# A change to a kernel

A Trainium2 kernel in Tile for eight cores. Each change is traced through the code before it is run; then its result is given, and at the end why.

## The inputs

From the reference program:

~~~python
D_MODEL = 1024
BATCH = 1
SEQ = 1024
DEPTH = 1
CHUNK = 64
EPS = 1e-6
CONV_CH = D_MODEL
CONV_WIDTH = 31
SGU_CH = D_MODEL
SGU_GROUPS = 8
SGU_GROUP_CH = SGU_CH // SGU_GROUPS
SGU_BLOCK = 128
IN_WIDTH = 2 * CONV_CH + 2 * SGU_CH + 2 * D_MODEL
PEER_HEADS = 8
PEER_N_KEYS = 128
PEER_N_EXPERTS = PEER_N_KEYS * PEER_N_KEYS
PEER_TOPK = 16
PEER_D_KEY = 256
PEER_D_HALF = PEER_D_KEY // 2
PEER_TOKEN_BLOCK = 128
kernel_name = "hybrid_conv_sgu_peer_adaln_block"
_drawn_inputs = setup_float32
def setup_float32(seed: int = 0) -> dict:
    key = jax.random.key(0)
    ks = jax.random.split(key, 24)
    f32 = jnp.float32
    L, D = DEPTH, D_MODEL
    def nrm(k, shape, scale):
        return jax.random.normal(k, shape, f32) * scale
    return {
        "x": nrm(ks[0], (BATCH, SEQ, D), 1.0),
        "c": nrm(ks[1], (BATCH, D), 1.0),
        "w_ada": nrm(ks[2], (L, D, 6 * D), 0.5 * D ** -0.5),
        "b_ada": nrm(ks[3], (L, 6 * D), 0.01),
        "g_norm1": 1.0 + nrm(ks[4], (L, D), 0.02),
        "w_in": nrm(ks[5], (L, D, IN_WIDTH), D ** -0.5),
        "conv_dw_w": nrm(ks[6], (L, CONV_WIDTH, CONV_CH), CONV_WIDTH ** -0.5),
        "conv_dw_b": nrm(ks[7], (L, CONV_CH), 0.01),
        "conv_ln_g": 1.0 + nrm(ks[8], (L, CONV_CH), 0.02),
        "conv_ln_b": nrm(ks[9], (L, CONV_CH), 0.01),
        "w_conv_out": nrm(ks[10], (L, CONV_CH, D), CONV_CH ** -0.5),
        "sgu_ln_g": 1.0 + nrm(ks[11], (L, SGU_CH), 0.02),
        "sgu_ln_b": nrm(ks[12], (L, SGU_CH), 0.01),
        "w_spatial": nrm(ks[13], (L, SGU_GROUPS, SGU_BLOCK, SGU_BLOCK), SGU_BLOCK ** -0.5),
        "b_spatial": 1.0 + nrm(ks[14], (L, SGU_GROUPS, SGU_BLOCK), 0.02),
        "w_sgu_out": nrm(ks[15], (L, SGU_CH, D), SGU_CH ** -0.5),
        "w_out": nrm(ks[16], (L, D, D), D ** -0.5),
        "g_norm2": 1.0 + nrm(ks[17], (L, D), 0.02),
        "w_query": nrm(ks[18], (L, D, PEER_HEADS * PEER_D_KEY), D ** -0.5),
        "sub_keys": nrm(ks[19], (L, PEER_HEADS, 2, PEER_N_KEYS, PEER_D_HALF), PEER_D_HALF ** -0.5),
        "expert_u": nrm(ks[20], (L, PEER_N_EXPERTS, D), D ** -0.5),
        "expert_v": nrm(ks[21], (L, PEER_N_EXPERTS, D), 1.0),
        "g_final": 1.0 + nrm(ks[22], (D,), 0.02),
    }
def setup_float32(seed=0):
    import zlib
    import numpy as np
    out = dict(_drawn_inputs(seed))
    spreads = {}
    factors = {'g_norm1': 3.98,
     'conv_dw_b': 64.0,
     'conv_ln_g': 200.0,
     'conv_ln_b': 200.0,
     'sgu_ln_g': 99.017,
     'sgu_ln_b': 200.0,
     'b_spatial': 85.835,
     'g_final': 22.046,
     'g_norm2': 46.895}
    for name, (base, spread) in spreads.items():
        noise = np.random.default_rng([zlib.crc32(name.encode()), seed]).standard_normal(out[name].shape)
        drawn = base * np.exp(spread * noise) if base else spread * noise
        out[name] = jnp.asarray(drawn.astype(out[name].dtype))
    for name, factor in factors.items():
        out[name] = (out[name] * factor).astype(out[name].dtype)
    return out
def setup_inputs():
    return {k: jnp.asarray(v).astype(jnp.bfloat16) for k, v in setup_float32(0).items()}
~~~

## The kernel

This version passes the check below. Parts that the changes do not touch are left out, as marked.

~~~python
from concourse import mybir
import concourse.bass as bass
from concourse.masks import make_identity
from concourse.kernels.custom_comms.mesh import tile_mesh_einops_device
BF = mybir.dt.bfloat16
F32 = mybir.dt.float32
U32 = mybir.dt.uint32
ALU = mybir.AluOpType
ACT = mybir.ActivationFunctionType
AX = mybir.AxisListType
EIGHT = ("core_a", "core_b", "hbm")
GROUPS = [list(range(8))]
EPS = 1e-6
DVE_TAPS = 19
ND = 128
PT = 32
PIECES = ND // PT
GT = 7
GS = 9
SPANS = ((0, 32), (32, 32), (64, 32), (96, 16), (112, 16))
def input_shard_spec():
    return {
        "w_ada": (None, None, EIGHT),
        "b_ada": (None, EIGHT),
        "conv_dw_w": (None, None, EIGHT),
        "conv_dw_b": (None, EIGHT),
        "expert_u": (None, EIGHT, None),
        "expert_v": (None, EIGHT, None),
    }
def kernel(tc, ins, outs):
    nc = tc.nc
    V, S, T = nc.vector, nc.scalar, nc.tensor
    pid = nc.sync.partition_id()
    def a2a(out, in_, pattern):
        tile_mesh_einops_device(tc, out, in_, rearrange=pattern, replica_groups=GROUPS)
    def gather(out, in_, pattern):
        tile_mesh_einops_device(tc, out, in_, repeat=pattern, replica_groups=GROUPS)
    with tc.sbuf_pool(name="sb", bufs=1) as pool, tc.psum_pool(name="ps", bufs=1) as pp, \
            tc.manual_schedule(engines={mybir.EngineType.PE, mybir.EngineType.SP, mybir.EngineType.DVE, mybir.EngineType.Activation, mybir.EngineType.Pool}):
        def t2(shape, dtype=BF, name="t2"):
            return pool.tile(shape, dtype, name=name, tag="t2k", bufs=8)
        def t4(shape, dtype=F32, name="t4"):
            return pool.tile(shape, dtype, name=name, tag="t4k", bufs=4)
        def mm(shape, dtype=F32, name="mm"):
            return pp.tile(shape, dtype, name=name, tag="mm", bufs=6)
        def sm(shape, dtype=F32, name="sm"):
            return pp.tile(shape, dtype, name=name, tag="sm", bufs=2)
        def keep(shape, dtype, name):
            return pool.tile(shape, dtype, name=name)
        ident = keep([128, 128], BF, "ident")
        make_identity(nc, ident[:])
        ones = keep([128, 128], BF, "ones")
        nc.gpsimd.memset(ones[:], 1.0 / 1024)
        onef = keep([128, 128], F32, "onef")
        nc.gpsimd.memset(onef[:], 1.0)
        jiota = keep([128, 128], U32, "jiota")
        nc.gpsimd.iota(jiota[:], pattern=[[1, 128]], base=0, channel_multiplier=0)
        mhalf = keep([128, 4], F32, "mhalf")
        nc.gpsimd.memset(mhalf[:], -0.5)
        def rsqrt(out, in_, scale=1.0):
            n, f = out.shape
            V.tensor_scalar(out=out, in0=in_, scalar1=scale, scalar2=EPS, op0=ALU.mult, op1=ALU.add)
            nc.gpsimd.tensor_tensor(out=out, in0=out, in1=mhalf[0:n, 0:f], op=ALU.pow)
        cr = keep([24, 128], BF, "cr")
        vr = keep([80, 128], BF, "vr")
        issued = []
        DEP = mybir.DependencyInfo(mybir.DependencyClass.Sync, mybir.DependencyReason.DATA)
        def load(out, in_, after=None):
            d = nc.sync.dma_start(out=out, in_=in_)
            if after is not None:
                tc.add_manual_dep(d.ins, after.ins.name, DEP, reason="keep the exchange's path free")
            if len(issued) >= 4:
                tc.add_manual_dep(d.ins, issued[-4].ins.name, DEP, reason="pace the loads")
            issued.append(d)
        def rows(eng, tile_, dst, ap, n):
            eng.dma_start(out=tile_[dst:dst + n, :], in_=ap.rearrange("o (r c) -> (o r) c", c=128))
        rows(nc.sync, cr, 0, ins["c"][:, :], 8)
        rows(S, cr, 8, ins["b_ada"][:, :], 6)
        rows(S, cr, 14, ins["g_norm1"][:, :], 8)
        xt = pool.tile([128, 8, 1024], BF, name="xt", tag="s16a")
        for i in range(4):
            nc.sync.dma_start(out=xt[:, i, :], in_=ins["x"][0, i * 128:(i + 1) * 128, :])
        wada = pool.tile([128, 8, 768], BF, name="wada", tag="wada")
        wav = ins["w_ada"][0].rearrange("(k p) c -> p k c", p=128)
        for q in range(4):
            nc.sync.dma_start(out=wada[:, 2 * q:2 * q + 2, :], in_=wav[:, 2 * q:2 * q + 2, :])
        win = pool.tile([128, 6, 8, 128], BF, name="win", tag="gr0")
        wiv = ins["w_in"][0].rearrange("(k p) (s g c) -> p s k g c", p=128, s=6, g=8)
        def load_win(s_, eng_load):
            eng_load(win[:, s_], wiv[:, s_, :, bass.ds(pid, 1), :].rearrange("p k o c -> p k (o c)"))
        for s_ in (1, 0):
            load_win(s_, lambda o, i: nc.sync.dma_start(out=o, in_=i))
        nc.sync.dma_start(out=vr[0:31, :], in_=ins["conv_dw_w"][0])
        rows(nc.sync, vr, 31, ins["conv_dw_b"][:, :], 1)
        rows(nc.sync, vr, 32, ins["conv_ln_g"][:, :], 8)
        rows(nc.sync, vr, 40, ins["conv_ln_b"][:, :], 8)
        rows(nc.sync, vr, 48, ins["g_norm2"][:, :], 8)
        nc.sync.dma_start(out=vr[56:64, :], in_=ins["g_final"].rearrange("(r c) -> r c", c=128))
        UT = pool.tile([128, 8, 2048], BF, name="UT", tag="s32u")
        sgu = pool.tile([128, 6, 1024], BF, name="sgu", tag="s32q")
# ... lines 101 to 108 left out
        S.activation(out=th[:], in_=vc[:, 0:8], func=ACT.Tanh, scale=0.5)
        cs = keep([128, 8], F32, "cs")
        V.scalar_tensor_tensor(out=cs[:], in0=th[:], scalar=1.0, in1=vc[:, 0:8], op0=ALU.add, op1=ALU.mult)
        c2 = keep([128, 8, 2], BF, "c2")
        V.tensor_scalar(out=c2[:, :, 0], in0=cs[:], scalar1=0.5, scalar2=None, op0=ALU.mult)
        V.scalar_tensor_tensor(out=c2[:, :, 1], in0=cs[:], scalar=0.5, in1=c2[:, :, 0], op0=ALU.mult, op1=ALU.subtract)
        ssq = keep([128, 8], F32, "ssq")
        rr = keep([128, 8], F32, "rr")
        def stats(hf):
            for i in range(4 * hf, 4 * hf + 4):
                junk = UT[:, i, 0:1024]
                if i % 2 == 0:
                    S.activation(out=junk, in_=xt[:, i, :], func=ACT.Square, accum_out=ssq[:, i:i + 1])
                else:
                    V.scalar_tensor_tensor(out=junk, in0=xt[:, i, :], scalar=1.0, in1=xt[:, i, :],
                                           op0=ALU.mult, op1=ALU.mult, accum_out=ssq[:, i:i + 1])
            cl = slice(4 * hf, 4 * hf + 4)
            rsqrt(rr[:, cl], ssq[:, cl], 1.0 / 1024)
        def diag(hf):
            for i in range(4 * hf, 4 * hf + 4):
                if i % 2:
                    S.activation(out=dr[:, i, :], in_=ident[:], func=ACT.Copy, scale=rr[:, i:i + 1])
                else:
                    V.tensor_scalar(out=dr[:, i, :], in0=ident[:], scalar1=rr[:, i:i + 1], scalar2=None, op0=ALU.mult)
        nT = pool.tile([128, 8, 1024], BF, name="nT", tag="s16b")
        def xhat_mm(hf, k):
            ps = mm([128, 512], name="xps")
            for i in range(4):
                T.matmul(ps[:, i * 128:(i + 1) * 128], lhsT=xt[:, 4 * hf + i, k * 128:(k + 1) * 128],
                         rhs=dr[:, 4 * hf + i, :], start=True, stop=True)
            return ps
        def xhat_out(hf, k, ps):
            dst = nT[:, k, hf * 512:(hf + 1) * 512]
            if k % 2 == 0:
                S.activation(out=dst, in_=ps[:], func=ACT.Identity, scale=sc1[:, k:k + 1], bias=modT[:, k:k + 1])
            else:
                V.tensor_scalar(out=dst, in0=ps[:], scalar1=sc1[:, k:k + 1], scalar2=modT[:, k:k + 1],
                                op0=ALU.mult, op1=ALU.add)
        stats(0)
        diag(0)
        early = [xhat_mm(0, k) for k in range(6)]
        mps = sm([128, 2, 6, 2], name="mps")
        for g, ks in ((0, range(6)), (1, range(6, 8))):
            for j in range(6):
                for k in ks:
                    T.matmul(mps[:, g, j, :], lhsT=wada[:, k, j * 128:(j + 1) * 128], rhs=c2[:, k, :],
                             start=(k == ks[0]), stop=(k == ks[-1]))
        modl = keep([128, 6], F32, "modl")
        V.tensor_reduce(out=modl[:], in_=mps[:].rearrange("p g j h -> p j g h"), axis=AX.XY, op=ALU.add)
        modb = keep([128, 6], F32, "modb")
        V.tensor_tensor(out=modb[:], in0=modl[:], in1=vc[:, 8:14], op=ALU.add)
        for i in range(4, 8):
            V.tensor_copy(xt[:, i, 0:6], modb[:])
        for i in range(4, 8):
            load(xt[:, i, :], ins["x"][0, i * 128:(i + 1) * 128, :])
        for s_ in (3, 2):
            load_win(s_, load)
        load(wsr[:], ins["w_spatial"][0].rearrange("g i j -> i g j"))
        load(gB, ins["sgu_ln_g"][0:1, :].partition_broadcast(128))
        load(bB, ins["sgu_ln_b"][0:1, :].partition_broadcast(128))
        load(bsB, ins["b_spatial"].rearrange("o g i -> o (g i)").partition_broadcast(128))
        load(xo, ins["x"][0, bass.ds(pid * 128, 128), :])
        for s_ in (4, 5):
            load_win(s_, load)
        uring = pool.tile([128, 6, 1024], BF, name="uring", tag="wada")
        uraw = []
        def load_u(n):
            for i in range(len(uraw), min(len(uraw) + n, done_u[0] + 6, 16)):
                u_ = uring[:, i % 6, :]
                load(u_, ins["expert_u"][0, i * 128:(i + 1) * 128, :])
                uraw.append(u_)
        done_u = [0]
        def u_transposes(n, pick=lambda i: True):
            for i in range(done_u[0], min(done_u[0] + n, 16)):
                load_u(i + 1 - len(uraw) if i >= len(uraw) else 0)
                ps = sm([128, 8, 128], BF, name="ups")
                for k in range(8):
                    T.transpose(ps[:, k, :], uraw[i][:, k * 128:(k + 1) * 128], ident[:])
                if pick(i):
                    S.activation(out=UT[:, :, i * 128:(i + 1) * 128], in_=ps[:], func=ACT.Copy)
                else:
                    V.tensor_copy(UT[:, :, i * 128:(i + 1) * 128], ps[:])
                done_u[0] += 1
                load_u(1)
        load_u(6)
        wcs = pool.tile([128, 2, 8, 1024], BF, name="wcs", tag="s32w")
        wsv = ins["w_sgu_out"][0].rearrange("(k p) c -> p k c", p=128)
        wcv = ins["w_conv_out"][0].rearrange("(k p) c -> p k c", p=128)
        modT = keep([128, 48], F32, "modT")
        gather(modT[:].rearrange("p (r j) -> p r j", r=8), modb[:], "R p j -> S p R j")
        sc1 = keep([128, 8], F32, "sc1")
        V.scalar_tensor_tensor(out=sc1[:], in0=modT[:, 8:16], scalar=1.0, in1=vc[:, 14:22], op0=ALU.add, op1=ALU.mult)
        g1h = keep([128, 8], F32, "g1h")
        sc2 = keep([128, 8], F32, "sc2")
        zp = t4([128, 30 + 1024], BF, name="zp")
        nc.gpsimd.memset(zp[:, 0:30], 0.0)
        def pT(s_, hf):
            ps = mm([128, 512], name="pps")
            for k in range(8):
                T.matmul(ps[:], lhsT=win[:, s_, k, :], rhs=nT[:, k, hf * 512:(hf + 1) * 512], start=(k == 0), stop=(k == 7))
            return ps
        def zhalf(hf):
            pg = pT(1, hf)
            tg = t2([128, 512], F32, name="tg")
            S.activation(out=tg[:], in_=pg[:], func=ACT.Tanh, scale=0.5)
            pv = pT(0, hf)
            V.scalar_tensor_tensor(out=zp[:, 30 + hf * 512:30 + (hf + 1) * 512], in0=tg[:], scalar=1.0, in1=pv[:],
                                   op0=ALU.add, op1=ALU.mult)
        acc = t4([128, 1024], F32, name="acc")
        first = 31 - DVE_TAPS
        def dve_taps(pairs):
            for hf, k in pairs:
                ah = acc[:, hf * 512:(hf + 1) * 512]
                src = zp[:, k + hf * 512:k + hf * 512 + 512]
                if k == first:
                    V.tensor_scalar(out=ah, in0=src, scalar1=dwh[:, k:k + 1], scalar2=dwb, op0=ALU.mult, op1=ALU.add)
                else:
                    V.scalar_tensor_tensor(out=ah, in0=src, scalar=dwh[:, k:k + 1], in1=ah, op0=ALU.mult, op1=ALU.add)
# ... lines 227 to 235 left out
        V.tensor_scalar(out=dwh[:], in0=vt[:, 0:31], scalar1=0.5, scalar2=None, op0=ALU.mult)
        dwb, lng, lnb, gn2, gfin = vt[:, 31:32], vt[:, 32:40], vt[:, 40:48], vt[:, 48:56], vt[:, 56:64]
# ... lines 238 to 242 left out
        V.tensor_scalar(out=g1h[:], in0=modT[:, 16:24], scalar1=0.5, scalar2=None, op0=ALU.mult)
        V.scalar_tensor_tensor(out=sc2[:], in0=modT[:, 32:40], scalar=1.0, in1=gn2, op0=ALU.add, op1=ALU.mult)
# ... lines 245 to 266 left out
        def conv_mm(hf):
            ps = mm([128, 512], name="cps")
            for k in range(first):
                T.matmul(ps[:], lhsT=dg[:, k, :], rhs=zp[:, k + hf * 512:k + hf * 512 + 512], start=(k == 0), stop=(k == first - 1))
            return ps
        zs = t2([128, 8, 128], name="zs")
        def conv_out(hf, ps):
            V.tensor_tensor(out=zs[:].rearrange("p a b -> p (a b)")[:, hf * 512:(hf + 1) * 512], in0=ps[:],
                            in1=acc[:, hf * 512:(hf + 1) * 512], op=ALU.add)
# ... lines 276 to 285 left out
        V.bn_aggr(out=mv[:], in_=st6[:])
# ... lines 287 to 291 left out
        V.tensor_scalar(out=vh[:], in0=vflat, scalar1=mv[:, 0:1], scalar2=vrs[:], op0=ALU.subtract, op1=ALU.mult)
        V.tensor_tensor(out=vh[:], in0=vh[:], in1=gB, op=ALU.mult)
        vl = t2([128, 1024], name="vl")
        V.tensor_tensor(out=vl[:], in0=vh[:], in1=bB, op=ALU.add)
# ... lines 296 to 299 left out
        S.activation(out=wsT[:], in_=wps[:], func=ACT.Copy)
# ... lines 301 to 304 left out
        S.activation(out=xoT[:], in_=xps[:], func=ACT.Copy)
# ... lines 306 to 309 left out
        gs_ = pool.tile([128, 8, 2, 128], BF, name="gs_", tag="t4k", bufs=4)
# ... lines 311 to 319 left out
        gr = pool.tile([128, 8, 2, 128], BF, name="gr", tag="t4k", bufs=4)
# ... lines 321 to 338 left out
        V.tensor_tensor(out=zq[:, 4:8, :], in0=zr[:, 4:8, :], in1=zr[:, 4:8, :], op=ALU.mult)
        load_u(6)
        wo = pool.tile([128, 8, 1024], BF, name="wo", tag="s16a")
# ... lines 342 to 346 left out
        wq = pool.tile([128, 8, 2048], BF, name="wq", tag="s32q")
# ... lines 348 to 356 left out
        V.scalar_tensor_tensor(out=var[:], in0=mu[:, 0:1], scalar=-1.0, in1=mu[:, 0:1], op0=ALU.mult, op1=ALU.mult)
        V.tensor_tensor(out=var[:], in0=var[:], in1=mu[:, 1:2], op=ALU.add)
        V.tensor_scalar(out=var[:], in0=var[:], scalar1=0.0, scalar2=None, op0=ALU.max)
# ... lines 360 to 362 left out
        V.tensor_scalar(out=dz[:, 0, :], in0=identf[:], scalar1=mu[:, 0:1], scalar2=rs[:], op0=ALU.mult, op1=ALU.mult)
        V.tensor_scalar(out=dz[:, 1, :], in0=identf[:], scalar1=rs[:], scalar2=None, op0=ALU.mult)
        mb = t4([128, 8, 128], F32, name="mb")
        def proj(q, w, src):
            ps = mm([128, 4, 128], name="prj")
            for i in range(4):
                for k in range(8):
                    T.matmul(ps[:, i, :], lhsT=w[:, k, (4 * q + i) * 128:(4 * q + i + 1) * 128], rhs=src[:, k, :],
                             start=(k == 0), stop=(k == 7))
            return ps
# ... lines 373 to 391 left out
        for q in range(2):
            ps = proj(q, wcs[:, 0], z2)
            tm = t2([128, 4, 128], F32, name="tm")
            V.scalar_tensor_tensor(out=tm[:], in0=gr[:, 4 * q:4 * q + 4, 0, :], scalar=1.0, in1=ps[:], op0=ALU.add, op1=ALU.mult)
            V.tensor_tensor(out=mg[:, 4 * q:4 * q + 4, :], in0=tm[:], in1=mb[:, 4 * q:4 * q + 4, :], op=ALU.add)
        for q in range(8):
            load(wq[:, q], wqv[:, q])
        u_transposes(2)
        hT = keep([128, 8, 128], F32, "hT")
        hq = t2([128, 8, 128], name="hq")
        for q in range(2):
            ps = proj(q, wo[:], mg)
            for i in range(4):
                k = 4 * q + i
                V.scalar_tensor_tensor(out=hT[:, k, :], in0=ps[:, i, :], scalar=g1h[:, k:k + 1], in1=xoT[:, k, :],
                                       op0=ALU.mult, op1=ALU.add)
            S.activation(out=hq[:, 4 * q:4 * q + 4, :], in_=hT[:, 4 * q:4 * q + 4, :], func=ACT.Square)
        u_transposes(16, lambda i: i % 2 == 0)
        rps = mm([128, 1], name="rps")
        for k in range(8):
            T.matmul(rps[:], lhsT=hq[:, k, :], rhs=ones[:, 0:1], start=(k == 0), stop=(k == 7))
# ... lines 413 to 415 left out
        rsqrt(r2[:], r2s[:])
        dn = t2([128, 128], F32, name="dn")
        V.tensor_scalar(out=dn[:], in0=identf[:], scalar1=r2[:], scalar2=None, op0=ALU.mult)
        skT = t4([128, 16, 128], BF, name="skT")
        def sk_transposes(q):
            ps = sm([128, 8, 128], BF, name="skps")
            for i in range(8):
                T.transpose(ps[:, i, :], skr[:, 8 * q + i, :], ident[:])
            return ps
        sk0 = sk_transposes(0)
        S.activation(out=skT[:, 0:8, :], in_=sk0[:], func=ACT.Copy)
        nps = mm([128, 128], name="nps")
        T.matmul(nps[:], lhsT=onef[:], rhs=dn[:], start=True, stop=True)
        sk1 = sk_transposes(1)
        n2f = t4([128, 8, 128], F32, name="n2f")
        n2 = t2([128, 8, 128], name="n2")
        for q in range(4):
            kk = slice(2 * q, 2 * q + 2)
            V.tensor_tensor(out=n2f[:, kk, :], in0=hT[:, kk, :], in1=nps[:].unsqueeze(1).to_broadcast([128, 2, 128]), op=ALU.mult)
            for k in (2 * q, 2 * q + 1):
                if k < 6:
                    S.activation(out=n2[:, k, :], in_=n2f[:, k, :], func=ACT.Identity, scale=sc2[:, k:k + 1], bias=modT[:, 24 + k:25 + k])
                else:
                    V.tensor_scalar(out=n2[:, k, :], in0=n2f[:, k, :], scalar1=sc2[:, k:k + 1], scalar2=modT[:, 24 + k:25 + k],
                                    op0=ALU.mult, op1=ALU.add)
        V.tensor_copy(skT[:, 8:16, :], sk1[:])
        n2a = pool.tile([128, 8, 8, 128], BF, name="n2a", tag="s16b")
        gather(n2a[:].rearrange("p r k t -> p r (k t)"), n2[:].rearrange("p k t -> p (k t)"), "R p f -> S p R f")
        key = pool.tile([128, 16, 128], U32, name="key", tag="s16a")
        keyf = key[:].bitcast(F32)
        def scores(q, qT):
            ss = mm([128, 4, 128], name="scps")
            for i in range(4):
                T.matmul(ss[:, i, :], lhsT=qT[:, i, :], rhs=skT[:, 4 * q + i, :], start=True, stop=True)
            V.scalar_tensor_tensor(out=key[:, 4 * q:4 * q + 4, :], in0=ss[:].bitcast(U32), scalar=0xFFFFFF80,
                                   in1=jiota[:].unsqueeze(1).to_broadcast([128, 4, 128]),
                                   op0=ALU.bitwise_and, op1=ALU.bitwise_or)
            cs_ = range(4 * q, 4 * q + 4)
            for c in cs_:
                V.max(out=tv[:, c, 0:8], in_=keyf[:, c, :])
            for c in cs_:
                V.match_replace(out=keyf[:, c, :], in_to_replace=tv[:, c, 0:8], in_values=keyf[:, c, :], imm_value=-3.0e38)
            for c in cs_:
                V.max(out=tv[:, c, 8:16], in_=keyf[:, c, :])
        topk = pool.tile([128, 2400], U32, name="topk", tag="gr0")
        used = [0]
        def carve(a, b, dtype):
            n = a * b
            ap = topk[:, used[0]:used[0] + n]
            used[0] += n
            if dtype != U32:
                ap = ap.bitcast(dtype)
            return ap.rearrange("p (a b) -> p a b", a=a)
        tv = carve(16, 16, F32)
        pend = None
        for q in range(4):
            ps = mm([128, 4, 128], name="qps")
            for i in range(4):
                c = 4 * q + i
                for k in range(8):
                    T.matmul(ps[:, i, :], lhsT=wq[:, k, c * 128:(c + 1) * 128], rhs=n2[:, k, :], start=(k == 0), stop=(k == 7))
            if pend is not None:
                scores(q - 1, pend)
            qT = t2([128, 4, 128], name="qT")
            S.activation(out=qT[:], in_=ps[:], func=ACT.Copy)
            pend = qT
        Vt = pool.tile([128, 16, 1024], BF, name="Vt", tag="s32q")
        vv = ins["expert_v"][0].rearrange("(i p) d -> p i d", p=128)
        for q in range(8):
            load(Vt[:, 2 * q:2 * q + 2, :], vv[:, 2 * q:2 * q + 2, :])
        ga = pool.tile([128, 16, 8, ND], BF, name="ga", tag="s32w")
        def phase_a(st):
            i, th_ = divmod(st, 2)
            ps = mm([128, 4, ND], name="aps")
            for k in range(8):
                T.matmul(ps[:], lhsT=UT[:, k, i * 128:(i + 1) * 128], rhs=n2a[:, 4 * th_:4 * th_ + 4, k, 0:ND],
                         start=(k == 0), stop=(k == 7))
            S.activation(out=ga[:, i, 4 * th_:4 * th_ + 4, :], in_=ps[:], func=ACT.Gelu_apprx_tanh)
        phase_a(0)
        scores(3, pend)
        for st in range(1, GT):
            phase_a(st)
        tvu = tv.bitcast(U32)
        ix = carve(16, 16, U32)
        V.tensor_scalar(out=ix, in0=tvu, scalar1=127, scalar2=None, op0=ALU.bitwise_and)
        val = carve(16, 16, U32)
        V.tensor_scalar(out=val, in0=tvu, scalar1=0xFFFFFF80, scalar2=None, op0=ALU.bitwise_and)
        ixh = carve(8, 16, U32)
        ixv = ix.rearrange("p (h two) j -> p h two j", two=2)
        valv = val.bitcast(F32).rearrange("p (h two) j -> p h two j", two=2)
        V.tensor_scalar(out=ixh, in0=ixv[:, :, 0, :], scalar1=7, scalar2=None, op0=ALU.logical_shift_left)
        cand = carve(8, 50, F32)
        ce = carve(8, 50, U32)
        def candidates(out, first_, second, op):
            off = 0
            for a, nb in ((0, 16), (1, 8), (2, 5), (3, 4), (4, 3)):
                V.tensor_tensor(out=out[:, :, off:off + nb], in0=first_[:, :, a:a + 1].to_broadcast([128, 8, nb]),
                                in1=second[:, :, 0:nb], op=op)
                off += nb
            for a in (5, 6, 7):
                V.tensor_tensor(out=out[:, :, off:off + 2], in0=first_[:, :, a:a + 1].to_broadcast([128, 8, 2]),
                                in1=second[:, :, 0:2], op=op)
                off += 2
            V.tensor_tensor(out=out[:, :, off:off + 8], in0=first_[:, :, 8:16],
                            in1=second[:, :, 0:1].to_broadcast([128, 8, 8]), op=op)
        candidates(cand, valv[:, :, 0, :], valv[:, :, 1, :], ALU.add)
        candidates(ce, ixh, ixv[:, :, 1, :], ALU.bitwise_or)
        m1 = keep([128, 8], F32, "m1")
        V.tensor_scalar(out=m1[:], in0=cand[:, :, 0], scalar1=1.0, scalar2=None, op0=ALU.add)
        V.tensor_tensor(out=cand, in0=cand, in1=m1[:].unsqueeze(2).to_broadcast([128, 8, 50]), op=ALU.subtract)
        V.scalar_tensor_tensor(out=ce, in0=cand.bitcast(U32), scalar=0xFFFFC000, in1=ce,
                               op0=ALU.bitwise_and, op1=ALU.bitwise_or)
        cef = ce.bitcast(F32)
# ... lines 529 to 533 left out
        for h in range(8):
            V.max(out=kv[:, h, 8:16], in_=cef[:, h, :])
        kvu = kv.bitcast(U32)
        d2 = carve(8, 16, U32)
        V.tensor_scalar(out=d2, in0=kvu, scalar1=0xFFFFC000, scalar2=None, op0=ALU.bitwise_and)
        e1 = carve(8, 16, U32)
        V.tensor_scalar(out=e1, in0=kvu, scalar1=0x3F80, scalar2=7, op0=ALU.bitwise_and, op1=ALU.logical_shift_right)
        e2 = carve(8, 16, U32)
        V.tensor_scalar(out=e2, in0=kvu, scalar1=127, scalar2=None, op0=ALU.bitwise_and)
        trio = keep([128, 3, 128], BF, "trio")
        V.tensor_copy(trio[:, 0, :], e1.rearrange("p h j -> p (h j)"))
        V.tensor_copy(trio[:, 1, :], e2.rearrange("p h j -> p (h j)"))
        ex = carve(8, 16, F32)
        S.activation(out=ex, in_=d2.bitcast(F32), func=ACT.Exp, bias=1.0)
        esum = keep([128, 8], F32, "esum")
        V.tensor_reduce(out=esum[:], in_=ex, axis=AX.X, op=ALU.add)
        einv = keep([128, 8], F32, "einv")
        V.reciprocal(einv[:], esum[:])
        V.tensor_tensor(out=trio[:, 2, :].rearrange("p (h j) -> p h j", h=8), in0=ex,
                        in1=einv[:].unsqueeze(2).to_broadcast([128, 8, 16]), op=ALU.mult)
        iot = t2([128, 128, 8], name="iot")
        nc.gpsimd.iota(iot[:], pattern=[[1, 128], [0, 8]], base=0, channel_multiplier=0, allow_small_or_imprecise_dtypes=True)
        for st in range(GT, GS):
            phase_a(st)
        tps = sm([128, 3, 128], BF, name="tps")
        for i in range(3):
            T.transpose(tps[:, i, :], trio[:, i, :], ident[:])
        triT = keep([128, 3, 128], BF, "triT")
        V.tensor_copy(triT[:], tps[:])
        gt_early = pool.tile([128, 2, 8, 16, PT], BF, name="gt_early", tag="gr0")
        Gr, Gsend = [gt_early[:, 0], gt_early[:, 1]], []
        def send_g(p, dst):
            a2a(dst.rearrange("p r i t -> p r (i t)"), Gsend[p][:].rearrange("p (s i) t -> p s (i t)", s=8), "R p S f -> S p R f")
        def one_hots(ch):
            t0 = ch * 8
            oa = t2([128, 128, 8], name="oa")
            ob = t2([128, 128, 8], name="ob")
            def bc(r):
                return triT[:, r, t0:t0 + 8].unsqueeze(1).to_broadcast([128, 128, 8])
            V.tensor_tensor(out=oa[:], in0=iot[:], in1=bc(0), op=ALU.is_equal)
            V.tensor_tensor(out=ob[:], in0=iot[:], in1=bc(1), op=ALU.is_equal)
            V.tensor_tensor(out=ob[:], in0=ob[:], in1=bc(2), op=ALU.mult)
            return oa, ob
        def gate_chunk(ch, oa, ob):
            p, c0 = divmod(ch, PT // 8)
            if c0 == 0:
                Gsend.append(pool.tile([128, 128, PT], BF, name="Gs", tag="wada" if p % 2 else "s16a"))
            for q in range(2):
                ps = mm([128, 4, 128], name="gps")
                for t in range(4):
                    T.matmul(ps[:, t, :], lhsT=ob[:, :, q * 4 + t], rhs=oa[:, :, q * 4 + t], start=True, stop=True)
                l0 = c0 * 8 + q * 4
                S.activation(out=Gsend[p][:, :, l0:l0 + 4], in_=ps[:].rearrange("p t j -> p j t"), func=ACT.Copy)
            if c0 == PT // 8 - 1 and p < 2:
                send_g(p, Gr[p])
        def gate_mult(p, i):
            t0, n = SPANS[p]
            V.tensor_tensor(out=ga[:, i, :, t0:t0 + n], in0=ga[:, i, :, t0:t0 + n],
                            in1=Gr[t0 // PT][:, :, i, t0 % PT:t0 % PT + n], op=ALU.mult)
        NCH = ND // 8
        oh = {}
        for ch in range(2):
            oh[ch] = one_hots(ch)
        for st in range(GS, 32):
            phase_a(st)
            ch = st - GS - 1
            if 0 <= ch < NCH:
                gate_chunk(ch, *oh.pop(ch))
                if ch + 2 < NCH:
                    oh[ch + 2] = one_hots(ch + 2)
            if ch >= NCH:
                for i in range(2 * (ch - NCH), 2 * (ch - NCH) + 2):
                    gate_mult(0, i)
        post = pool.tile([128, 16384], BF, name="post", tag="s32u")
        for p in range(2, PIECES):
            Gr.append(post[:, (p - 2) * 4096:(p - 1) * 4096].rearrange("p (r i t) -> p r i t", r=8, i=16))
            send_g(p, Gr[p])
        done_m = 2 * (32 - GS - 1 - NCH)
        for i in range(done_m, 16):
            gate_mult(0, i)
        fin_state = {}
        def receive(p, half):
            t0, n = SPANS[p]
            yr = t2([128, 8, 4, n], name="yr")
            a2a(yr[:].rearrange("p r k t -> p r (k t)"), ysend(p, half).rearrange("p s k t -> p s (k t)"), "R p S f -> S p R f")
            if half == 0:
                fin_state[p] = (pool.tile([128, 8, PT], BF, name="hg", bufs=2)[:, :, 0:n], pool.tile([128, 8, PT], BF, name="fq", bufs=2)[:, :, 0:n])
            hg, fq = fin_state[p]
            ks = slice(4 * half, 4 * half + 4)
            bc = [128, 4, n]
            ysum = pool.tile([128, 4, PT], F32, name="ysum", bufs=2)[:, :, 0:n]
            if p == len(SPANS) - 1 and half:
                rp = mm(bc, name="rp")
                for r in range(8):
                    T.matmul(rp[:], lhsT=ident[:], rhs=yr[:, r], start=(r == 0), stop=(r == 7))
                src = rp[:]
            else:
                V.tensor_reduce(out=ysum, in_=yr[:].rearrange("p r k t -> p k t r"), axis=AX.X, op=ALU.add)
                src = ysum
            V.tensor_tensor(out=ysum, in0=src, in1=modT[:, 40 + 4 * half:44 + 4 * half].unsqueeze(2).to_broadcast(bc), op=ALU.mult)
            V.tensor_tensor(out=ysum, in0=ysum, in1=hT[:, ks, t0:t0 + n], op=ALU.add)
            S.activation(out=fq[:, ks, :], in_=ysum, func=ACT.Square)
            V.tensor_tensor(out=hg[:, ks, :], in0=ysum, in1=gfin[:, ks].unsqueeze(2).to_broadcast(bc), op=ALU.mult)
        def ysend(p, half):
            t0, n = SPANS[p]
            o = 8192 + t0 * 64 + half * 32 * n
            return post[:, o:o + 32 * n].rearrange("p (s k t) -> p s k t", s=8, k=4)
        def norm(p):
            hg, fq = fin_state[p]
            n = SPANS[p][1]
            fps = sm([n, 1], name="fps")
            for k in range(8):
                T.matmul(fps[:], lhsT=fq[:, k, :], rhs=ones[:, 0:1], start=(k == 0), stop=(k == 7))
            fs = pool.tile([PT, 1], F32, name="fs", bufs=2)[0:n]
            V.tensor_copy(fs, fps[:])
            fr = pool.tile([PT, 1], F32, name="fr", bufs=2)[0:n]
            rsqrt(fr, fs)
            ops_ = sm([n, 8, 128], BF, name="ops_")
            for k in range(8):
                T.transpose(ops_[:, k, :], hg[:, k, :], ident[:])
            fin_state[p] = (ops_, fr)
        def finish(p):
            ops_, fr = fin_state[p]
            t0, n = SPANS[p]
            fin = t2([PT, 1024], name="fin")[0:n]
            V.tensor_scalar(out=fin[:, 0:640], in0=ops_[:, 0:5, :].rearrange("p k d -> p (k d)"), scalar1=fr, scalar2=None, op0=ALU.mult)
            S.activation(out=fin[:, 640:1024], in_=ops_[:, 5:8, :].rearrange("p k d -> p (k d)"), func=ACT.Copy, scale=fr)
            fa = pool.tile([PT, 8, 1024], BF, name="fa", tag="s16b")[0:n]
            gather(fa, fin, "R p f -> S p R f")
            nc.sync.dma_start(out=outs[0][0].rearrange("(r t) d -> t r d", r=8)[t0:t0 + n], in_=fa)
        NP = len(SPANS)
        for p, (t0, n) in enumerate(SPANS):
            for k in range(8):
                ps = mm([128, 8, n], name="yps")
                for i in range(16):
                    T.matmul(ps[:], lhsT=Vt[:, i, k * 128:(k + 1) * 128], rhs=ga[:, i, :, t0:t0 + n], start=(i == 0), stop=(i == 15))
                S.activation(out=ysend(p, k // 4)[:, :, k % 4, :], in_=ps[:], func=ACT.Copy)
                if k == 0 and p + 1 < NP:
                    for i in range(16):
                        gate_mult(p + 1, i)
                late = 3 if n < PT else 0
                if p and k == 1 + late:
                    norm(p - 1)
                if p and k == 2 + late:
                    finish(p - 1)
                if k % 4 == 3:
                    receive(p, k // 4)
        norm(NP - 1)
        finish(NP - 1)
~~~

## The check

Each version is built for the chip and then run in the instruction-level simulator with its race detector on. The run must end, and the outputs must be finite and agree with the reference within bounds. A version can fail by a data race, a semaphore race, a deadlock, NaN or inf, wrong values, a read of memory that it has not written, or a refusal by the build. The simulator fills memory that was never written with NaN and refuses most reads of bytes that still belong to an earlier tile. Tile gives a tile its slot at its first write; tiles of one tag take their slots in the order in which the code first writes them, while other ready work may be reordered; a deadlock over slots is found when the kernel is built.

## Change 1, to the kernel above

~~~diff
--- before.py
+++ after.py
@@ -12,20 +12,19 @@
 GROUPS = [list(range(8))]
 EPS = 1e-6
 DVE_TAPS = 19
-ND = 128
+ND = 96
+NS = 32
+STEPS = 32
 PT = 32
-PIECES = ND // PT
 GT = 7
 GS = 9
-SPANS = ((0, 32), (32, 32), (64, 32), (96, 16), (112, 16))
+SPANS = ((0, 32), (32, 32), (64, 32), (96, 32))
 def input_shard_spec():
     return {
         "w_ada": (None, None, EIGHT),
         "b_ada": (None, EIGHT),
         "conv_dw_w": (None, None, EIGHT),
         "conv_dw_b": (None, EIGHT),
-        "expert_u": (None, EIGHT, None),
-        "expert_v": (None, EIGHT, None),
     }
 def kernel(tc, ins, outs):
     nc = tc.nc
@@ -51,6 +50,8 @@
         make_identity(nc, ident[:])
         ones = keep([128, 128], BF, "ones")
         nc.gpsimd.memset(ones[:], 1.0 / 1024)
+        zero = keep([128, 128], BF, "zero")
+        nc.gpsimd.memset(zero[:], 0.0)
         onef = keep([128, 128], F32, "onef")
         nc.gpsimd.memset(onef[:], 1.0)
         jiota = keep([128, 128], U32, "jiota")
@@ -172,10 +173,11 @@
             load_win(s_, load)
         uring = pool.tile([128, 6, 1024], BF, name="uring", tag="wada")
         uraw = []
+        euv = ins["expert_u"].rearrange("o (r i p) d -> (o r) i p d", r=8, p=128)
         def load_u(n):
             for i in range(len(uraw), min(len(uraw) + n, done_u[0] + 6, 16)):
                 u_ = uring[:, i % 6, :]
-                load(u_, ins["expert_u"][0, i * 128:(i + 1) * 128, :])
+                load(u_, euv[bass.ds(pid, 1), i].rearrange("o p d -> (o p) d"))
                 uraw.append(u_)
         done_u = [0]
         def u_transposes(n, pick=lambda i: True):
@@ -439,8 +441,10 @@
                     V.tensor_scalar(out=n2[:, k, :], in0=n2f[:, k, :], scalar1=sc2[:, k:k + 1], scalar2=modT[:, 24 + k:25 + k],
                                     op0=ALU.mult, op1=ALU.add)
         V.tensor_copy(skT[:, 8:16, :], sk1[:])
-        n2a = pool.tile([128, 8, 8, 128], BF, name="n2a", tag="s16b")
-        gather(n2a[:].rearrange("p r k t -> p r (k t)"), n2[:].rearrange("p k t -> p (k t)"), "R p f -> S p R f")
+        n2a = pool.tile([128, 8, 8, ND], BF, name="n2a", tag="s16b")
+        gather(n2a[:], n2[:, :, 0:ND], "R p k t -> S p R k t")
+        n2x = t2([128, 8, 4, NS], name="n2x")
+        nc.gpsimd.tensor_copy(n2x[:], n2[:, :, ND:128].unsqueeze(2).to_broadcast([128, 8, 4, NS]))
         key = pool.tile([128, 16, 128], U32, name="key", tag="s16a")
         keyf = key[:].bitcast(F32)
         def scores(q, qT):
@@ -480,9 +484,9 @@
             S.activation(out=qT[:], in_=ps[:], func=ACT.Copy)
             pend = qT
         Vt = pool.tile([128, 16, 1024], BF, name="Vt", tag="s32q")
-        vv = ins["expert_v"][0].rearrange("(i p) d -> p i d", p=128)
+        vv = ins["expert_v"].rearrange("o (r i p) d -> p (o r) i d", r=8, p=128)
         for q in range(8):
-            load(Vt[:, 2 * q:2 * q + 2, :], vv[:, 2 * q:2 * q + 2, :])
+            load(Vt[:, 2 * q:2 * q + 2, :], vv[:, bass.ds(pid, 1), 2 * q:2 * q + 2, :].rearrange("p o i d -> p (o i) d"))
         ga = pool.tile([128, 16, 8, ND], BF, name="ga", tag="s32w")
         def phase_a(st):
             i, th_ = divmod(st, 2)
@@ -493,8 +497,14 @@
             S.activation(out=ga[:, i, 4 * th_:4 * th_ + 4, :], in_=ps[:], func=ACT.Gelu_apprx_tanh)
         phase_a(0)
         scores(3, pend)
+        n2r = t2([128, 8, 128], name="n2r")
         for st in range(1, GT):
             phase_a(st)
+            if st in (2, 3):
+                ps = mm([128, 4, 128], name="nrp")
+                for i in range(4):
+                    T.matmul(ps[:, i, :], lhsT=n2x[:, 4 * (st - 2) + i].rearrange("p j t -> p (j t)"), rhs=ident[:], start=True, stop=True)
+                S.activation(out=n2r[:, 4 * (st - 2):4 * (st - 2) + 4, :], in_=ps[:], func=ACT.Copy)
         tvu = tv.bitcast(U32)
         ix = carve(16, 16, U32)
         V.tensor_scalar(out=ix, in0=tvu, scalar1=127, scalar2=None, op0=ALU.bitwise_and)
@@ -551,6 +561,14 @@
         V.reciprocal(einv[:], esum[:])
         V.tensor_tensor(out=trio[:, 2, :].rearrange("p (h j) -> p h j", h=8), in0=ex,
                         in1=einv[:].unsqueeze(2).to_broadcast([128, 8, 16]), op=ALU.mult)
+        pick = keep([128, 4, 128], BF, "pick")
+        nc.gpsimd.memset(pick[:], 0.0)
+        for j in range(4):
+            nc.gpsimd.tensor_copy(pick[:, j, j * NS:(j + 1) * NS], ident[:, ND:128])
+        sel = keep([128, NS], BF, "sel")
+        nc.gpsimd.tensor_copy(sel[:], ident[:, 0:NS])
+        for j in range(1, 4):
+            nc.gpsimd.tensor_tensor(out=sel[:], in0=sel[:], in1=ident[:, j * NS:(j + 1) * NS], op=ALU.add)
         iot = t2([128, 128, 8], name="iot")
         nc.gpsimd.iota(iot[:], pattern=[[1, 128], [0, 8]], base=0, channel_multiplier=0, allow_small_or_imprecise_dtypes=True)
         for st in range(GT, GS):
@@ -559,6 +577,14 @@
         for i in range(3):
             T.transpose(tps[:, i, :], trio[:, i, :], ident[:])
         triT = keep([128, 3, 128], BF, "triT")
+        sxp = mm([128, 3, STEPS], name="sxp")
+        for j in range(4):
+            T.matmul(sxp[:], lhsT=pick[:, j, :], rhs=trio[:].rearrange("p r (s j) -> p r s j", j=4)[:, :, :, j],
+                     start=(j == 0), stop=(j == 3))
+        sx = keep([128, 3, STEPS], F32, "sx")
+        V.tensor_copy(sx[:], sxp[:])
+        sidx = keep([128, STEPS], U32, "sidx")
+        V.scalar_tensor_tensor(out=sidx[:], in0=sx[:, 0, :], scalar=128.0, in1=sx[:, 1, :], op0=ALU.mult, op1=ALU.add)
         V.tensor_copy(triT[:], tps[:])
         gt_early = pool.tile([128, 2, 8, 16, PT], BF, name="gt_early", tag="gr0")
         Gr, Gsend = [gt_early[:, 0], gt_early[:, 1]], []
@@ -577,7 +603,7 @@
         def gate_chunk(ch, oa, ob):
             p, c0 = divmod(ch, PT // 8)
             if c0 == 0:
-                Gsend.append(pool.tile([128, 128, PT], BF, name="Gs", tag="wada" if p % 2 else "s16a"))
+                Gsend.append(pool.tile([128, 128, PT], BF, name="Gs", tag="s16a" if p % 2 else "wada"))
             for q in range(2):
                 ps = mm([128, 4, 128], name="gps")
                 for t in range(4):
@@ -590,7 +616,36 @@
             t0, n = SPANS[p]
             V.tensor_tensor(out=ga[:, i, :, t0:t0 + n], in0=ga[:, i, :, t0:t0 + n],
                             in1=Gr[t0 // PT][:, :, i, t0 % PT:t0 % PT + n], op=ALU.mult)
+        def fetch(dst, table, st):
+            nc.gpsimd.indirect_dma_start(out=dst, out_offset=None, in_=ins[table][0],
+                                         in_offset=bass.IndirectOffsetOnAxis(ap=sidx[:, st:st + 1], axis=0))
+        urows, nxt = {}, [0, 0, 0]
+        dots = keep([128, STEPS], F32, "dots")
+        hs = keep([128, STEPS], F32, "hs")
+        hsel = keep([128, STEPS, NS], BF, "hsel")
+        def fetch_u(n):
+            for st in range(nxt[0], min(nxt[0] + n, STEPS)):
+                if st % 2 == 0:
+                    t_ = t4([128, 2, 1024], BF, name="urow")
+                    urows[st], urows[st + 1] = t_[:, 0], t_[:, 1]
+                fetch(urows[st], "expert_u", st)
+                nxt[0] += 1
+        def dot(n):
+            for st in range(nxt[1], min(nxt[1] + n, STEPS)):
+                r_ = urows.pop(st)
+                V.scalar_tensor_tensor(out=r_, in0=r_, scalar=1.0, in1=n2r[:].rearrange("p k c -> p (k c)"),
+                                       op0=ALU.mult, op1=ALU.mult, accum_out=dots[:, st:st + 1])
+                nxt[1] += 1
+                if st % 4 == 3:
+                    g = slice(st - 3, st + 1)
+                    S.activation(out=hs[:, g], in_=dots[:, g], func=ACT.Gelu_apprx_tanh)
+                    V.tensor_tensor(out=hs[:, g], in0=hs[:, g], in1=sx[:, 2, g], op=ALU.mult)
+                    V.tensor_tensor(out=hsel[:, g, :], in0=sel[:].unsqueeze(1).to_broadcast([128, 4, NS]),
+                                    in1=hs[:, g].unsqueeze(2).to_broadcast([128, 4, NS]), op=ALU.mult)
+                if st % 2:
+                    fetch_u(2)
         NCH = ND // 8
+        fetch_u(8)
         oh = {}
         for ch in range(2):
             oh[ch] = one_hots(ch)
@@ -601,16 +656,30 @@
                 gate_chunk(ch, *oh.pop(ch))
                 if ch + 2 < NCH:
                     oh[ch + 2] = one_hots(ch + 2)
+                if ch % 2:
+                    dot(1)
             if ch >= NCH:
-                for i in range(2 * (ch - NCH), 2 * (ch - NCH) + 2):
-                    gate_mult(0, i)
+                dot(1)
+                gate_mult(0, ch - NCH)
         post = pool.tile([128, 16384], BF, name="post", tag="s32u")
-        for p in range(2, PIECES):
-            Gr.append(post[:, (p - 2) * 4096:(p - 1) * 4096].rearrange("p (r i t) -> p r i t", r=8, i=16))
-            send_g(p, Gr[p])
-        done_m = 2 * (32 - GS - 1 - NCH)
-        for i in range(done_m, 16):
+        Gr.append(post[:, 0:4096].rearrange("p (r i t) -> p r i t", r=8, i=16))
+        send_g(2, Gr[2])
+        for i in range(32 - GS - 1 - NCH, 16):
             gate_mult(0, i)
+        vbuf = pool.tile([128, 8, 1024], BF, name="vbuf", tag="s16a")
+        def fetch_v(n):
+            for st in range(nxt[2], min(nxt[2] + n, STEPS)):
+                fetch(vbuf[:, st % 8, :], "expert_v", st)
+                nxt[2] += 1
+        fetch_v(8)
+        yx = sm([128, 8, NS], name="yx")
+        def sparse_v(c):
+            if c == 0:
+                T.matmul(yx[:], lhsT=zero[:], rhs=Vt[:, 0, 0:8 * NS], start=True, stop=False, skip_group_check=True)
+            for st in range(4 * c, 4 * c + 4):
+                for k in range(8):
+                    T.matmul(yx[:, k, :], lhsT=vbuf[:, st % 8, k * 128:(k + 1) * 128], rhs=hsel[:, st, :],
+                             start=False, stop=(st == STEPS - 1), skip_group_check=True)
         fin_state = {}
         def receive(p, half):
             t0, n = SPANS[p]
@@ -622,21 +691,15 @@
             ks = slice(4 * half, 4 * half + 4)
             bc = [128, 4, n]
             ysum = pool.tile([128, 4, PT], F32, name="ysum", bufs=2)[:, :, 0:n]
-            if p == len(SPANS) - 1 and half:
-                rp = mm(bc, name="rp")
-                for r in range(8):
-                    T.matmul(rp[:], lhsT=ident[:], rhs=yr[:, r], start=(r == 0), stop=(r == 7))
-                src = rp[:]
-            else:
-                V.tensor_reduce(out=ysum, in_=yr[:].rearrange("p r k t -> p k t r"), axis=AX.X, op=ALU.add)
-                src = ysum
+            V.tensor_reduce(out=ysum, in_=yr[:].rearrange("p r k t -> p k t r"), axis=AX.X, op=ALU.add)
+            src = ysum
             V.tensor_tensor(out=ysum, in0=src, in1=modT[:, 40 + 4 * half:44 + 4 * half].unsqueeze(2).to_broadcast(bc), op=ALU.mult)
             V.tensor_tensor(out=ysum, in0=ysum, in1=hT[:, ks, t0:t0 + n], op=ALU.add)
             S.activation(out=fq[:, ks, :], in_=ysum, func=ACT.Square)
             V.tensor_tensor(out=hg[:, ks, :], in0=ysum, in1=gfin[:, ks].unsqueeze(2).to_broadcast(bc), op=ALU.mult)
         def ysend(p, half):
             t0, n = SPANS[p]
-            o = 8192 + t0 * 64 + half * 32 * n
+            o = 4096 + t0 * 64 + half * 32 * n
             return post[:, o:o + 32 * n].rearrange("p (s k t) -> p s k t", s=8, k=4)
         def norm(p):
             hg, fq = fin_state[p]
@@ -661,22 +724,45 @@
             fa = pool.tile([PT, 8, 1024], BF, name="fa", tag="s16b")[0:n]
             gather(fa, fin, "R p f -> S p R f")
             nc.sync.dma_start(out=outs[0][0].rearrange("(r t) d -> t r d", r=8)[t0:t0 + n], in_=fa)
-        NP = len(SPANS)
-        for p, (t0, n) in enumerate(SPANS):
+        def receive_sparse(p):
+            t0, n = SPANS[p]
+            hg = pool.tile([128, 8, PT], BF, name="hg", bufs=2)
+            fq = pool.tile([128, 8, PT], BF, name="fq", bufs=2)
+            fin_state[p] = (hg, fq)
+            bc = [128, 8, n]
+            xs = t2(bc, F32, name="xs")
+            V.tensor_tensor(out=xs[:], in0=yx[:], in1=modT[:, 40:48].unsqueeze(2).to_broadcast(bc), op=ALU.mult)
+            V.tensor_tensor(out=xs[:], in0=xs[:], in1=hT[:, :, t0:t0 + n], op=ALU.add)
+            S.activation(out=fq[:], in_=xs[:], func=ACT.Square)
+            V.tensor_tensor(out=hg[:], in0=xs[:], in1=gfin.unsqueeze(2).to_broadcast(bc), op=ALU.mult)
+        NP = len(SPANS) - 1
+        todo = 0
+        for p, (t0, n) in enumerate(SPANS[:NP]):
             for k in range(8):
                 ps = mm([128, 8, n], name="yps")
                 for i in range(16):
                     T.matmul(ps[:], lhsT=Vt[:, i, k * 128:(k + 1) * 128], rhs=ga[:, i, :, t0:t0 + n], start=(i == 0), stop=(i == 15))
                 S.activation(out=ysend(p, k // 4)[:, :, k % 4, :], in_=ps[:], func=ACT.Copy)
-                if k == 0 and p + 1 < NP:
-                    for i in range(16):
-                        gate_mult(p + 1, i)
-                late = 3 if n < PT else 0
-                if p and k == 1 + late:
+                if p + 1 < NP:
+                    gate_mult(p + 1, 2 * k)
+                    gate_mult(p + 1, 2 * k + 1)
+                dot(2 if k < 3 else 1)
+                if p and k == 1:
                     norm(p - 1)
-                if p and k == 2 + late:
+                if p and k == 2:
                     finish(p - 1)
                 if k % 4 == 3:
                     receive(p, k // 4)
+                if (8 * p + k) % 2 and 8 * p + k >= 9:
+                    sparse_v(todo)
+                    fetch_v(4)
+                    todo += 1
+        while todo < STEPS // 4:
+            sparse_v(todo)
+            fetch_v(4)
+            todo += 1
         norm(NP - 1)
+        receive_sparse(NP)
         finish(NP - 1)
+        norm(NP)
+        finish(NP)
~~~

### Trace

1. Hunks in order.
- Constants: `ND` 96, `NS` 32, `STEPS` 32, four `SPANS`; `PIECES` goes. The expert tables leave the shard spec.
- `zero`: a new constant. `euv` and `vv` take rows by `pid`.
- `n2a` becomes [128,8,8,96] with a 4-D gather; `n2x` (tag t2k) holds 32 tokens four times.
- `n2r` (t2k) is made through two "nrp" banks. `pick`, `sel`, `sxp`, `sx`, `sidx` are added.
- `Gs` tags are swapped. `fetch`, `fetch_u`, `dot` use t4k; `vbuf` uses s16a; `yx` uses tag sm.
- `post` is re-laid. The last span gets `receive_sparse`, and the final loop runs three spans.

2. Does each core load the right experts? `expert_u` is now [1,16384,1024]. With r=8, i=16, p=128, `euv[bass.ds(pid, 1), i]` is rows pid·2048 + i·128 onward. `vv` splits alike. The gates use `(s i)` on e1, so core s owns e1 = 16s+i, the same rows. `pid` lives on sync, and `load` issues on `nc.sync`. Consistent.

3. Who writes `n2x` and `n2r`? Pool copies `n2[:, :, ND:128]` broadcast over four, SBUF to SBUF, legal for Pool. At st=2, k=0..3, and at st=3, k=4..7, a matmul against `ident` gives row j·32+t as token 96+t, columns k·128+c. One nrp tile is 4·128·4 = 2048 bytes, one bank. ACT fills both halves of `n2r` before any `dot`. All bytes are written.

4. Are indices right? `pick[:, j, j*NS:(j+1)*NS]` takes `ident[:, ND:128]`, so output partition j·32+t selects token 96+t. The rhs is slot 4s+j. The other three j contribute zeros, so `sxp` holds entry 4s+j exactly. All 128 slots appear once in 32 steps. `sidx` = 128·e1+e2: at most 16383, exact in fp32, inside the 16384 rows of `ins[table][0]`. `memset` precedes the copies on `pick`, and `sel` starts with a copy. Reads of Pool output in other partitions do not arise, since these operations stay lane-wise. Closed.

5. Do the t4k slots rotate? `fetch_u(8)` makes four 4 KiB tiles, matching bufs=4; `skT` was last read by `scores(3)`. `dot` at st=1 pops row 1, row 0 having been popped at st=0, then `fetch_u(2)` first writes a fifth tile, whose slot comes free after that dot. At st=23 steps 30 and 31 are fetched; later calls find `nxt[0]` at 32. Pool waits on DVE for an earlier dot only, and that dot needed an earlier fetch. No cycle.

6. Are there 32 dots before they are needed? In the st loop, ch runs −1 to 21. Odd ch below 12 gives 6, ch 12..21 gives 10: 16. Span 0 gives 2+2+2+1+1+1+1+1 = 11: 27. Span 1 gives 2, 2, 1: 32 at k=2. The first `sparse_v(0)` comes at 8p+k=9, after 31 dots. It reads `hsel` 0..3, written by the group at st=3. `sparse_v(7)` is at index 23, long after. Gates: `gate_mult(0, ch - NCH)` covers 0..9 and the range starts at 32−9−1−12 = 10. Spans 1 and 2 receive 2k and 2k+1 for k 0..7, all sixteen, before their matmuls.

7. Is the in-place dot sound? `out=r_` equals `in0` in the same order, and `accum_out` is an fp32 column; `hs` follows for four columns, then `hsel`. `dots` and `hs` are consumed across DVE and ACT, with dependencies tracked. A finite row enters, so a finite sum leaves.

8. t2k slots: during the gates, `iot`, `n2r` and two pairs are six tiles; a new pair makes eight. The old pair is released by its own matmuls, which precede the new pair on PE. Eight bufs suffice. Later `yr`, `fin` and `xs` are short-lived.

9. `Gs` and `vbuf`: piece 0 goes to wada, 1 to s16a, 2 to wada after send 0. `vbuf` is 8·1024·2 = 16 KiB in s16a, after send 1 has read its tile. Steps 0..7 fill slots; `sparse_v(0)` reads slots 0..3, `fetch_v(4)` then refills them with 8..11. The last trip c=7 reads steps 28..31 in slots 4..7, fetched after c=5. Each refill is a tracked write after read.

10. Does `yx` choke the sm tag? Two slots: at p=1, k=1, `norm(0)` writes `fps` and `ops_` first, and only then does `sparse_v(0)` write `yx`. It takes the slot of `fps` once DVE copied it. `fps` of `norm(1)` takes the slot of `ops_` after `finish(0)`; it is copied out, and `ops_` of `norm(1)` needs that same free slot. With slots drawn from a free pool, this works: `yx` keeps one, the rest pass through the other. The same holds at `norm(2)`, whose transposes do not wait on `yx`. `receive_sparse` then frees it. A strictly alternating choice would stick, but allocation draws from a free pool.

11. `yx` accumulation: the zero matmul has `start=True` over all 256 columns (1 KiB, one bank), writing zeros and setting the bits. All later ones use `start=False`. The Trainium skill says in its PSUM page that a matmul without the flag adds where the bit is set; no other start touches that bank. `Vt` is loaded and finite, so zero times it is zero. `yx[:]` is 3-D while its rhs is 2-D; both count 256 columns, and no printed check speaks against it.

12. `receive_sparse`: `yx` is the only PSUM input, next to `modT`. `hg` and `fq` are the fourth of their tags with bufs=2, after `norm(1)` used the second. `hT[:, :, 96:128]` and output rows 96..127 are right. `post`: `Gr[2]` is 0..4096, `ysend` reaches 4096+4096+2048 = 10240. No overlap.

13. Space: the new kept tiles are 256+1024+64+384+128+128+128+2048 = 4160 bytes; tag maxima do not grow. The total cannot be formed, since kept tiles sit in omitted lines.

14. The token split, indices, counts and slots all close. The riskiest new access is `yx` holding one of two sm slots across `norm(1)`, closed by the `fps` copy freeing the other. The residue is build risk: about 4 KiB more SBUF and the indirect and mixed-rank operands. The forecast is that it passes.

Verdict before the run: it passes the check (chance of passing: 74 in 100).

### Result

The version passed the check.

## Why change 1 passed

A near version deadlocked:

~~~text
concourse.bass_interp.DeadlockException: Deadlock detected!
Tile urow_2393 (needed by I-2396, InstDMACopy from kernel.py::620) is waiting for a slot of tag 't4k' of pool 'sb' (bufs=4); all of that tag's slots are held by urow_2220, urow_2303, urow_2332, urow_2364.
If the tiles on a line above must be live at the same time, raise bufs= for their tag or give some of them another tag.
Core 0, ins I-2399, InstRemoteDMABroadcastHostgenTriggerAnt from custom_comms/mesh.py::135 deadlocked waiting for instruction I-2396, InstDMACopy from kernel.py::620 to start in instruction I-2399
[cut]
~~~

From that version to this one:

~~~diff
--- before.py
+++ after.py
@@ -643,5 +643,6 @@
                     V.tensor_tensor(out=hsel[:, g, :], in0=sel[:].unsqueeze(1).to_broadcast([128, 4, NS]),
                                     in1=hs[:, g].unsqueeze(2).to_broadcast([128, 4, NS]), op=ALU.mult)
-                fetch_u(1)
+                if st % 2:
+                    fetch_u(2)
         NCH = ND // 8
         fetch_u(8)
~~~

The tightest place is the t4k ring: four `urow` tiles of two rows each, refilled by Pool while DVE empties them. `if st % 2:` before `fetch_u(2)` asks for a new tile only after the two dots that read the rows of an old one.

The near version called `fetch_u(1)` after every dot. In span 0 the dots at k=0, 1 and 2 cover steps 16 to 21, and k=3 does step 22. Its fetch opens a tile for row 30 while the held tiles carry rows 22/23, 24/25, 26/27 and 28/29, and row 23 is unread. That fetch, I-2396, waits for a slot. `receive(0, 0)` follows, and the message shows its likely trigger, I-2399, waiting for I-2396 to start. DVE's `tensor_reduce` of `yr` needs that exchange, and `dot` 23 comes after it in DVE's code order at k=4. The circle closes. The message names the four held tiles and I-2399; the DVE leg is read from the code, since the text is cut.

Here step 22 fetches nothing. Rows 30 and 31 are requested after step 23, when rows 22 and 23 are both read. The rule comes from code and message: a slot is released only after its tile's last access, here the dot that reads its second row.

On a chip. No chip run of this version is shown, and a pass in the simulator leaves that open.

The trace in hindsight. The forecast was right. Step 5 decided it: the fifth tile is first written after `dot` at st=1, and st=23 fetches steps 30 and 31; both recount correctly. Step 5 is incomplete, though: "Pool waits on DVE for an earlier dot only" leaves out that DVE also waits for exchanges which Pool triggers, the leg on which the near version hung.

The other counts hold: 16 dots before the spans, 27 after span 0, 32 at k=2 of span 1, and 4160 bytes of new kept tiles. The pass settles the doubts about space, mixed-rank operands in the zero matmul, and the sm slots for the checker. Step 10 leaned on a free-pool choice of slots; step 13 could not total omitted lines.

To carry over. When one tile holds several fetched rows, check that the fetch opening a new tile is issued after the last read of the old one, and that no exchange queued behind that fetch stands before that read on the reading engine.
